# A change to a kernel

A Trainium2 kernel in raw Bass. Each change is traced through the code before it is run; then its result is given, and at the end why.

## The inputs

From the reference program:

~~~python
D_MODEL = 1024
BATCH = 1
SEQ = 512
DEPTH = 2
DEC_BATCH = 1
DEC_SEQ = 512
PAST_LEN = 128
GRID_W = 64
EPS = 1e-6
MLA_HEADS = 8
QK_NOPE = 64
QK_ROPE = 32
V_DIM = 64
Q_LORA = 256
KV_LORA = 256
ROPE_THETA = 10000.0
ATTN_BLOCK = 128
MLA_WIDTH = MLA_HEADS * V_DIM
NA_HEADS = 8
NA_DIM = 64
NA_WIN_H = 8
NA_WIN_W = 16
NA_WIDTH = NA_HEADS * NA_DIM
MIX0_WIDTH = MLA_WIDTH + NA_WIDTH
IN0_SIZES = (Q_LORA, KV_LORA, QK_ROPE, NA_WIDTH, NA_WIDTH, NA_WIDTH, MIX0_WIDTH)
IN0_WIDTH = sum(IN0_SIZES)
ML_HEADS = 4
ML_INNER = 2 * D_MODEL
ML_DIM = ML_INNER // ML_HEADS
ML_CONV = 5
QKV_BLOCK = 4
QKV_NB = ML_INNER // QKV_BLOCK
ML_CHUNK = 128
N_EVEN = (DEPTH + 1) // 2
N_ODD = DEPTH // 2
kernel_name = 'hybrid_mla_natten_mlstm_encoder'
~~~

The reference program's inputs, by name, type and shape:

~~~text
x_prompt: float32 [1, 512, 1024]
x_sample: float32 [1, 512, 1024]
c_prompt: float32 [1, 1024]
c_sample: float32 [1, 1024]
g_norm: float32 [2, 1024]
w_ada: float32 [2, 1024, 3072]
b_ada: float32 [2, 3072]
g_final: float32 [1024]
w_in0: float32 [1, 1024, 3104]
g_qlat: float32 [1, 256]
g_kvlat: float32 [1, 256]
w_uq: float32 [1, 256, 768]
w_ukv: float32 [1, 256, 1024]
na_rpb: float32 [1, 8, 15, 31]
w_out0: float32 [1, 1024, 1024]
w_in1: float32 [1, 1024, 4096]
conv_w: float32 [1, 5, 2048]
conv_b: float32 [1, 2048]
w_q: float32 [1, 512, 4, 4]
w_k: float32 [1, 512, 4, 4]
w_v: float32 [1, 512, 4, 4]
w_gate: float32 [1, 6144, 16]
b_gate: float32 [1, 16]
g_mh: float32 [1, 2048]
skip: float32 [1, 2048]
w_out1: float32 [1, 2048, 1024]
~~~

## The kernel

This version passes the check below. Parts that the changes do not touch are left out, as marked.

~~~python
import concourse.bass as bass
from concourse import mybir
F32 = mybir.dt.float32
F32R = mybir.dt.float32r
ALU = mybir.AluOpType
ACT = mybir.ActivationFunctionType
AX = mybir.AxisListType
P = 128
D = 1024
T = 512
G = 2
DC = D // P
TM = T // P
EPS = 1e-6
LAT = 256
HEADS = 8
NOPE, ROPE, VD = 64, 32, 64
QK = NOPE + ROPE
NA_D = 64
GRID_W = 64
ROWS = T // GRID_W
WIN_W = 16
INNER = 2048
IC = INNER // P
ML_H = 4
HC = IC // ML_H
ML_D = INNER // ML_H
TAPS = 5
NEG = -1e30
RPB_R, RPB_C = 15, 31
PADW = 128
BANDS = 14
VA = dict(c=(0, 16), gn=(16, 32), bada=(32, 80), gfin=(80, 88), gq=(88, 90), gkv=(90, 92), convb=(92, 108))
VB = dict(convw=(0, 80), gmh=(80, 96), skip=(96, 112))
CONST = {}
_at = 0
for _n, _w in (("ident", P), ("perm", P), ("ones", P), ("cos", T), ("sin", T), ("dmf", P), ("dmb", P),
               ("sel", 8 * P), ("band", GRID_W), ("blk", 32), ("mf", 1), ("mb", 1), ("eps", 1), ("one", 1), ("mhalf", 1)):
    CONST[_n] = (_at, _at + _w)
    _at += _w
CONST_W = _at
B_LAT, B_NAQK, B_NAV, B_KR = 0, 4, 12, 16
B_GATE, B_OUT0 = 17, 25
B_XM, B_Z, B_OUT1 = 33, 49, 65
B_END = 81
SLOTS = 3
PAIRS = 2
def trunk(nc, xs, vec_srcs, w_ada, w_in0, w_uq, w_ukv, rpb, w_out0, w_in1, w_q, w_k, w_v, w_gate, b_gate,
          w_out1, const_in, out):
    a_rows = nc.dram_tensor("a_rows", (2 * ML_H, T), F32, kind="Internal").ap()
    rpb_pad = nc.dram_tensor("rpb_pad", (HEADS * RPB_R, PADW), F32, kind="Internal").ap()
    sems = {}
    def sem(name):
        if name not in sems:
            sems[name] = nc.alloc_semaphore(name)
        return sems[name]
    free = [0]
    nc.alloc_sbuf_tensor("arena", [P, 53200], F32)
    arena_at = nc.sbuf_base - 4 * 53200
    def take(n, at=None):
        lo = free[0] if at is None else at
        if at is None:
            free[0] += (n + 7) // 8 * 8
        assert lo + n <= 53200, (lo, n)
        return nc.alloc_sbuf_tensor_at(f"at_{lo}_{n}", [P, n], F32, offset=arena_at + 4 * lo)[:, :]
    def chunks(ap, w):
        return ap.rearrange("p (c w) -> p c w", w=w)
    def take_r(name, n, at=None):
        lo = free[0] if at is None else at
        if at is None:
            free[0] += n
        assert lo + n <= 53200, (name, lo, n)
        return nc.alloc_sbuf_tensor_at(name, [P, n], F32R, offset=arena_at + 4 * lo)[:, :]
    const = take(CONST_W)
    def cst(name, rows=P):
        a, b = CONST[name]
        return const[0:rows, a:b]
    ident = cst("ident")
    vecA, vecB = take(P), take(P)
    mod = take(2 * 24 * G).rearrange("p (l c g) -> p l c g", l=2, g=G)
    scl = take(2 * DC * G).rearrange("p (l c g) -> p l c g", l=2, g=G)
    rsx = take(TM * G).rearrange("p (m g) -> p m g", g=G)
    rsg = take(TM)
    modg = take(2 * 24).rearrange("p (l c) -> p l c", l=2)
    sclg = take(2 * DC).rearrange("p (l c) -> p l c", l=2)
    bif = take(2)
    Gt = chunks(take(IC * P), P)
    BDv = chunks(take(IC * P), P)
    Weff = chunks(take(2 * IC * 40), 40)
    xT = chunks(take(DC * T), T)
    htmp_lo = free[0]
    htmp = chunks(take(2 * T), T)
    rstd = take(T)
    yrs = take(TM)
    warm = take(1)
    whi = take_r("w_hi", PAIRS * DC * P).rearrange("p (s k n) -> p s k n", s=PAIRS, k=DC)
    wlo = take_r("w_lo", PAIRS * DC * P).rearrange("p (s k n) -> p s k n", s=PAIRS, k=DC)
    ring_lo = free[0]
    wring = take(SLOTS * DC * P).rearrange("p (s k n) -> p s k n", s=SLOTS, k=DC)
    acc_lo = free[0]
    acc = take(T)
    LAYER = free[0]
    def at_layer():
        free[0] = LAYER
    at_layer()
    rowsA, rowsB = take(P), take(P)
    siluc = take(DC * G)
    padt = take(PADW)
    rpbt = take(32)
    Araw = take(3 * 64).rearrange("p (w c i) -> p w c i", w=3, i=4)
    X = take(3 * IC * P).rearrange("p (w c m) -> p w c m", w=3, m=P)
    wg = chunks(take(3 * IC * 16), 16)
    ada_w = chunks(take(4 * 3 * D), 3 * D)
    modrow = take(3 * D)
    x1 = chunks(take(D), D)
    xsq = htmp.rearrange("p c w -> p (c w)")
    ssx = take(TM * G).rearrange("p (m g) -> p m g", g=G)
    PROLOGUE_END = free[0]
    at_layer()
    uq = chunks(take(2 * 768), 768)
    ukv = chunks(take(2 * 1024), 1024)
    lat = chunks(take(4 * T), T)
    kr = take(T)
    Pt = chunks(take(3 * T, at=LAYER), T)
    PT = chunks(take(2 * T, at=LAYER + 3 * T), T)
    T2 = chunks(take(2 * 896, at=LAYER + 5 * T), 896)
    sb = chunks(take(2 * T, at=LAYER + 5 * T + 2 * 896), T)
    sq = chunks(take(2 * T), T)
    lnv = take(T)
    n_lo = free[0]
    naq = chunks(take(4 * T), T)
    nak = chunks(take(4 * T), T)
    nav = chunks(take(4 * T), T)
    k_lo = free[0]
    kcat = chunks(take(8 * T), T)
    vmla = chunks(take(4 * T), T)
    nmx = take(64)
    rsum = take(64)
    rinv = take(64)
    q_lo = free[0]
    qcat = chunks(take(8 * T), T)
    otok = chunks(take(4 * D), D)
    sg0 = chunks(take(2 * T, at=LAYER), T)
    otmp = chunks(take(2 * T, at=LAYER + 2 * T), T)
    o_lo = q_lo + 8 * T
    xin = chunks(take(4 * D, at=53200 - 4 * D), D)
    assert PROLOGUE_END <= 53200 - 4 * D
    t0 = chunks(take(3 * T, at=o_lo), T)
    t1 = chunks(take(3 * T, at=o_lo + 3 * T), T)
    lsq = chunks(take(4 * T, at=q_lo), T)
    dg = take(T, at=q_lo)
    navT = chunks(take(2 * T, at=n_lo + 3 * 4 * T + 8 * T), T)
    lnl = chunks(take(2 * T, at=q_lo + 4 * T), T)
    lrs = chunks(take(2 * T, at=q_lo + 6 * T), T)
    qpe = chunks(take(2 * T, at=o_lo + 6 * T), T)
    def pair(name, hi_at, lo_at, n=DC):
        return (chunks(take_r(name + "_hi", n * T, at=hi_at), T), chunks(take_r(name + "_lo", n * T, at=lo_at), T))
    h_A = pair("h_a", k_lo, o_lo)
    h_D = pair("h_d", n_lo, n_lo + DC * T)
    o_D = pair("o_d", n_lo + 2 * DC * T, q_lo)
    assert n_lo + 3 * DC * T <= q_lo
    at_layer()
    xm = chunks(take(IC * T), T)
    xc = chunks(take(IC * T), T)
    L1 = free[0]
    h_E = pair("h_e", L1, L1 + DC * T)
    free[0] = L1 + 2 * DC * T
    yconv = chunks(take(2 * T, at=free[0]), T)
    sq1 = chunks(take(2 * T), T)
    sg1 = chunks(take(2 * T), T)
    lnv1 = take(T)
    utmp = htmp
    u_H = pair("u_h", LAYER, LAYER + IC * T, n=IC)
    Vs = pair("v_g", L1, L1 + 4 * T, n=4)
    kks = pair("kk_g", L1 + 8 * T, L1 + 12 * T, n=4)
    pts = pair("pt_g", L1 + 8 * T, L1 + 12 * T, n=4)
    Pn = chunks(take(4 * T, at=L1 + 16 * T), T)
    gA = take(T, at=L1 + 20 * T)[0:8, :]
    xcs = pair("xc_g", L1 + 21 * T, L1 + 25 * T, n=4)
    assert L1 + 29 * T <= 53200
    Dm = chunks(take(4 * T, at=ring_lo), T)
    Am = chunks(take(2 * T, at=ring_lo + 4 * T), T)
    Abc = chunks(take(2 * T, at=htmp_lo), T)
    g_rows = [take(T, at=L1 + (16 + n) * T) for n in range(4)] + [take(T, at=ring_lo + n * T) for n in range(2)]
    free[0] = acc_lo
    cols = take(64).rearrange("p (m k r) -> p m k r", m=4, k=2)
    den = chunks(take(8), 2)
    bnst = take(4 * 6)
    mv = take(8).rearrange("p (m k) -> p m k", k=2)
    hrs = take(8)
    hln = take(8)
    yst = chunks(take(4 * D, at=LAYER), D)
    PS = [nc.alloc_psum_tensor(f"ps{n}", [P, T], F32) for n in range(8)]
    def ps(n):
        return PS[n][:, :]
    def va(name, n=0):
        return vecA[:, VA[name][0] + n:VA[name][0] + n + 1]
    def vb(name, n=0):
        return vecB[:, VB[name][0] + n:VB[name][0] + n + 1]
    def w_src(b):
        def cut(w, lo, n=P):
            return w[:, lo:lo + n].rearrange("(k p) n -> p k n", p=P)
        if b < B_NAQK:
            return cut(w_in0, b * P)
        if b < B_KR:
            return cut(w_in0, 544 + (b - B_NAQK) * P)
        if b == B_KR:
            return cut(w_in0, 512)
        if b < B_OUT0:
            return cut(w_in0, 2080 + (b - B_GATE) * P)
        if b < B_XM:
            return cut(w_out0, (b - B_OUT0) * P)
        if b < B_Z:
            return cut(w_in1, (b - B_XM) * P)
        if b < B_OUT1:
            return cut(w_in1, INNER + (b - B_Z) * P)
        j, half = divmod(b - B_OUT1, 2)
        return cut(w_out1[half * D:(half + 1) * D, :], j * P)
    streamed = [SLOTS]
    def first_weights(sp):
        for b in range(SLOTS):
# ... lines 222 to 248 left out
    ADA = 2 * DC
    with nc.Block() as block:
        @block.sync
        def _(sp):
            sp.dma_start(const, const_in[:, :]).then_inc(sem("p_const"), 16)
            for k, (tile, row, src) in enumerate(vec_srcs):
                t = rowsA if tile == 0 else rowsB
                n = src.shape[0]
                sp.wait_ge(sem("p_zero"), 2)
                sp.dma_start(t[row:row + n, :], src).then_inc(sem("p_rows"), 16)
            for m in range(TM):
                sp.dma_start(xin[:, m], xs[0, m * P:(m + 1) * P, :]).then_inc(sem("x_in"), 16)
            for b in range(ADA):
                l, k = divmod(b, DC)
                if b >= 4:
                    sp.wait_ge(sem("p_ada_used"), b - 3)
                sp.dma_start(ada_w[:, b % 4], w_ada[l, k * P:(k + 1) * P, :]).then_inc(sem(f"p_w{b % 4}"), 16)
            first_weights(sp)
# ... lines 267 to 345 left out
        def _(act):
            act.wait_ge(sem("p_vec"), 1)
            act.activation(siluc.rearrange("p (k g) -> p g k", g=G),
                           vecA[:, 0:16].rearrange("p (g k) -> p g k", g=G), ACT.Silu).then_inc(sem("p_silu"), 1)
            act.wait_ge(sem("x_in"), 16 * TM)
            for n in range(G * TM):
                g_, m = divmod(n, TM)
                if n:
                    act.wait_ge(sem("p_ssx"), n)
                if g_:
                    act.wait_ge(sem("p_x1"), 16 * (m + 1))
                act.activation(xsq, x1[:, 0] if g_ else xin[:, m], ACT.Square, accum_out=ssx[:, m, g_:g_ + 1])\
                    .then_inc(sem("p_ssx"), 1)
            for b in range(PAIRS):
                act_split_first(act, b)
# ... lines 361 to 437 left out
    def dve_h(dve, n, l, h):
        for c in range(DC + 1):
            if c < DC:
                if n == 0:
                    dve.wait_ge(sem("xT_copied"), c + 1)
                if c >= 2:
                    dve.wait_ge(sem("h_lo"), DC * n + c - 1)
                dve.scalar_tensor_tensor(htmp[:, c % 2], xT[:, c], sclg[:, l, c:c + 1], rstd, ALU.mult, ALU.mult)\
                    .then_inc(sem("h_scaled"), 1)
            if c >= 1:
# ... lines 448 to 453 left out
    def act_h(act, n, l, h, which=range(DC)):
# ... lines 455 to 479 left out
    with nc.Fori(0, G) as g:
        with nc.Block() as block:
            @block.sync
            def _(sp):
                stream_weights(sp, 3)
                for k in range(2):
                    for dst, w, a, e in ((uq[:, k, 0:512], w_uq, 0, NOPE), (uq[:, k, 512:768], w_uq, NOPE, QK),
                                         (ukv[:, k, 0:512], w_ukv, 0, NOPE), (ukv[:, k, 512:1024], w_ukv, NOPE, NOPE + VD)):
                        src = w[k * P:(k + 1) * P, :].rearrange("p (h d) -> p h d", h=HEADS)[:, :, a:e]
                        sp.dma_start(dst.rearrange("p (h d) -> p h d", h=HEADS), src).then_inc(sem("up_in"), 16)
                stream_weights(sp, B_GATE)
# ... lines 491 to 547 left out
            def dve_copy(o, i, s):
                return nc.vector.tensor_scalar(o, i, s, None, ALU.mult)
# ... lines 550 to 583 left out
            def act_x(act, c):
                act.wait_ge(sem("xT_full"), c + 1)
                act.activation(xT[:, c], ps(c % 4), ACT.Copy).then_inc(sem("xT_copied"), 1)
            @block.scalar
            def _(act):
                for c in range(3):
                    act_x(act, c)
                for c in range(DC):
                    if c + 3 < DC:
                        act_x(act, c + 3)
                    act_h(act, 0, 0, h_A, (c,))
                for b in range(B_GATE):
                    if b % 2:
                        act_split(act, b + PAIRS)
                        continue
                    if b == B_NAQK + 2:
                        for c in range(4):
                            act.wait_ge(sem("a_ev_dve" if c % 2 else "a_ev_act"), c // 2 + 1)
                            act.activation(lsq[:, c], lat[:, c], ACT.Square).then_inc(sem("lat_sq"), 1)
                    if b == B_NAV:
                        for n in range(2):
                            act.wait_ge(sem("lat_ms"), n + 1)
                            act.activation(lnl[:, n], ps(5 + n), ACT.Ln, bias=cst("eps"), scale=1.0 / LAT)\
                                .then_inc(sem("lat_ln"), 1)
                        for n in range(2):
                            act.wait_ge(sem("lat_ln"), n + 1)
                            act.activation(lrs[:, n], lnl[:, n], ACT.Exp, scale=-0.5).then_inc(sem("lat_rstd"), 1)
                    act.wait_ge(sem("blk_done"), b + 1)
                    if b >= B_NAV + 2:
                        evacuate_nav(act, act_copy, b - 2)
                    evacuate(act_copy, b).then_inc(sem("a_ev_act"), 1)
                    act_split(act, b + PAIRS)
        QS = QK ** -0.5
        J_KR, J_QPE, J_QN, J_QR, J_KN, J_V, J_END = 0, 1, 3, 7, 9, 13, 17
# ... lines 618 to 621 left out
            def _(act):
                for n in range(2):
                    act.wait_ge(sem("b_full"), J_QPE + n + 1)
                    act.activation(qpe[:, n], b_bank(J_QPE + n), ACT.Copy, scale=QS).then_inc(sem("b_act"), 1)
                for p in range(4):
                    act.wait_ge(sem("b_full"), J_QN + p + 1)
                    for e in range(2):
                        act.activation(qcat[0:64, 2 * p + e], b_bank(J_QN + p)[64 * e:64 * e + 64], ACT.Copy, scale=QS)\
                            .then_inc(sem("b_act"), 1)
                act.wait_ge(sem("b_kpe"), 1)
                for h in range(1, HEADS):
                    act.activation(kcat[64:96, h], kcat[64:96, 0], ACT.Copy).then_inc(sem("b_kpes"), 1)
            @block.vector
            def _(dve):
                dve.wait_ge(sem("b_full"), J_KR + 1)
                dve.tensor_tensor(t1[0:32, 2], b_bank(J_KR)[0:32], cst("sin", 32), ALU.mult).then_inc(sem("b_t1"), 1)
                dve.wait_ge(sem("b_t1"), 1)
                dve.wait_ge(sem("b_t0"), 1)
                dve.tensor_tensor(kcat[64:96, 0], t0[0:32, 2], t1[0:32, 2], ALU.add).then_inc(sem("b_kpe"), 1)
                for k in range(2):
                    dve.wait_ge(sem("b_full"), J_QR + k + 1)
                    dve.tensor_tensor(t1[:, k], b_bank(J_QR + k), cst("sin"), ALU.mult).then_inc(sem("b_t1"), 1)
                for h in range(HEADS):
                    k, lo = h // 4, 32 * (h % 4)
                    dve.wait_ge(sem("b_t1"), 2 + k)
                    dve.wait_ge(sem("b_t0"), 2 + k)
                    dve.tensor_tensor(qcat[64:96, h], t0[lo:lo + 32, k], t1[lo:lo + 32, k], ALU.add)\
                        .then_inc(sem("b_qr"), 1)
                for p in range(4):
                    dve.wait_ge(sem("b_full"), J_KN + p + 1)
                    for e in range(2):
                        dve.tensor_copy(kcat[0:64, 2 * p + e], b_bank(J_KN + p)[64 * e:64 * e + 64])\
                            .then_inc(sem("b_kn"), 1)
                for m in range(TM):
                    dve.wait_ge(sem("b_full"), J_V + m + 1)
                    dve.tensor_copy(vmla[:, m], b_bank(J_V + m)).then_inc(sem("b_v"), 1)
            @block.gpsimd
            def _(pool):
                pool.tensor_tensor(t0[0:32, 2], kr[0:32, :], cst("cos", 32), ALU.mult).then_inc(sem("b_t0"), 1)
                for k in range(2):
                    pool.wait_ge(sem("b_act"), k + 1)
                    pool.tensor_tensor(t0[:, k], qpe[:, k], cst("cos"), ALU.mult).then_inc(sem("b_t0"), 1)
            @block.sync
            def _(sp):
                sp.sem_clear(sem("x_in"))
                for name in ("w_first", "w_hi_first", "w_lo_first"):
                    sp.sem_clear(sem(name))
                stream_weights(sp, B_GATE)
# ... lines 670 to 702 left out
        UN = 2 * HEADS * TM
        with nc.Block() as block:
            SB = (0, 1, 6, 7)
            LT, LV = 2, 4
            @block.sync
            def _(sp):
                for h in range(HEADS):
                    if h >= 2:
                        sp.wait_ge(sem("c_bias"), TM * (h - 1))
                    for rr in range(2):
                        src = bass.AP(tensor=rpb_pad.tensor, offset=h * RPB_R * PADW + (1 - rr) * PADW,
                                      ap=[[1, GRID_W], [PADW, BANDS], [1, GRID_W]])
                        sp.dma_start(T2[64 * rr:64 * rr + 64, h % 2].rearrange("p (e k) -> p e k", k=GRID_W), src)\
                            .then_inc(sem(f"t2_in{h % 2}"), 16)
                stream_weights(sp, B_GATE)
            @block.gpsimd
            def _(pool):
                band = cst("band").unsqueeze(1).to_broadcast([P, BANDS, GRID_W])
                for h in range(HEADS):
                    pool.wait_ge(sem(f"t2_in{h % 2}"), 32 * (h // 2 + 1))
                    t = T2[:, h % 2].rearrange("p (e k) -> p e k", k=GRID_W)
                    pool.tensor_tensor(t, t, band, ALU.add).then_inc(sem("t2_ready"), 1)
# ... lines 725 to 790 left out
            def _(act):
                for i in range(UN + LT):
                    if i < UN:
                        act.wait_ge(sem("c_max"), i + 1)
                        if i >= 3:
                            act.wait_ge(sem("c_t"), i - 2)
                        src = ps(SB[i % 4]) if i < UN // 2 else sb[:, i % 2]
                        act.activation(Pt[:, i % 3], src, ACT.Exp, bias=nmx[:, i:i + 1],
                                       accum_out=rsum[:, i:i + 1]).then_inc(sem("c_exp"), 1)
                    if i >= LT:
                        j = i - LT
                        act.wait_ge(sem("c_t"), j + 1)
                        if j >= 2:
                            act.wait_ge(sem("c_pv"), j - 1)
                        act.activation(PT[:, j % 2], ps(2 + j % 2), ACT.Copy).then_inc(sem("c_ptc"), 1)
        def residual(n, b0, kblocks, src, l, sqb, src_ready):
            def on_pe(pe):
# ... lines 808 to 825 left out
                for m in range(TM):
                    for k, part in enumerate((acc, sqb[:, (DC - 1) % 2])):
                        last = pe.matmul(ps(0)[:, m:m + 1], part[:, m * P:(m + 1) * P], cst("ones")[:, 0:1],
                                         start=(k == 0), stop=(k == 1))
                last.then_inc(sem("ms_full"), 1)
            def on_dve(dve):
                for j in range(DC):
                    for q in range(kblocks):
                        dve_split(dve, b0 + kblocks * j + q + PAIRS)
                    dve.wait_ge(sem("blk_done"), b0 + kblocks * (j + 1))
                    dve.scalar_tensor_tensor(xT[:, j], ps(4 + j % 4), modg[:, l, 16 + j:17 + j], xT[:, j],
                                             ALU.mult, ALU.add).then_inc(sem("x_upd"), 1)
            def on_act(act):
                for j in range(DC):
# ... lines 840 to 842 left out
                    if j >= 2:
                        act.wait_ge(sem("sq_added"), (DC - 1) * (n - 1) + j - 1)
                    act.activation(sqb[:, j % 2], xT[:, j], ACT.Square).then_inc(sem("sq_done"), 1)
                    if l == 1:
                        act.wait_ge(sem("sq_done"), DC * l + j + 1)
                        act.activation(xT[:, j], xT[:, j], ACT.Copy, scale=va("gfin", j)).then_inc(sem("x_gfin"), 1)
            return on_pe, on_dve, on_act
        with nc.Block() as block:
            d_pe, d_dve, d_act = residual(1, B_OUT0, 1, o_D, 0, sq, "d_o")
            @block.sync
            def _(sp):
                stream_weights(sp, B_XM)
            @block.gpsimd
            def _(pool):
                pool_squares(pool, 1, sq)
            @block.tensor
            def _(pe):
                for c in range(DC):
                    if c >= 2:
                        pe.wait_ge(sem("d_tmp"), c - 1)
                    for m in range(TM):
                        pe.transpose(ps(c % 2)[:, m * P:(m + 1) * P], otok[:, m, c * P:(c + 1) * P], ident)
                    if c == 1:
                        pe_project_two(pe, B_GATE, (ps(2), ps(3)), h_D, 1)
                    if c >= 2:
                        pe_project(pe, B_GATE + c, ps(2 + c % 2), h_D)
                d_pe(pe)
            @block.scalar
            def _(act):
                act_h(act, 1, 0, h_D)
                for c in range(DC):
                    act.wait_ge(sem("blk_done"), B_GATE + c + 1)
                    act.activation(sg0[:, c % 2], ps(2 + c % 2), ACT.Silu).then_inc(sem("d_sg"), 1)
                    act_split(act, B_GATE + c + PAIRS)
                    act.wait_ge(sem("d_tmp"), c + 1)
                    act.activation(o_D[0][:, c], otmp[:, c % 2], ACT.Copy).then_inc(sem("d_hi"), 1)
                d_act(act)
            @block.vector
            def _(dve):
                dve_h(dve, 1, 0, h_D)
                for c in range(DC):
                    dve.wait_ge(sem("d_sg"), c + 1)
                    if c >= 2:
                        dve.wait_ge(sem("d_o"), c - 1)
                    dve.tensor_tensor(otmp[:, c % 2], ps(c % 2), sg0[:, c % 2], ALU.mult).then_inc(sem("d_tmp"), 1)
                    dve_split(dve, B_GATE + c + PAIRS)
                    dve.wait_ge(sem("d_hi"), c + 1)
                    dve.tensor_tensor(o_D[1][:, c], otmp[:, c % 2], o_D[0][:, c].bitcast(F32), ALU.subtract)\
                        .then_inc(sem("d_o"), 1)
                d_dve(dve)
        E_BANK, GATE_BANK = 4, 7
# ... lines 894 to 932 left out
        def pe_gates(pe, c):
            pe.wait_ge(sem("e_xc"), c + 1)
            for a, src in ((0, xc), (1, xm)):
                last = pe.matmul(ps(GATE_BANK)[0:40], Weff[:, 2 * c + a], src[:, c],
                                 start=(c == 0 and a == 0), stop=(c == IC - 1 and a == 1))
            if c == IC - 1:
                last.then_inc(sem("f_pre"), 1)
        def act_gates(act):
            act.wait_ge(sem("f_abs"), 1)
            act.activation(gE, gE, ACT.Exp, scale=-1.0).then_inc(sem("f_act"), 1)
            act.wait_ge(sem("f_act"), 1)
            act.activation(gE, gE, ACT.Ln, bias=cst("one", 8)).then_inc(sem("f_act"), 1)
        def act_floor(act):
            act.wait_ge(sem("f_bm"), 1)
            act.activation(gE, gE, ACT.Exp, scale=-1.0).then_inc(sem("f_fl"), 1)
        def dve_gates(dve, meanwhile, then):
            n = [0]
            def link(ins):
                n[0] += 1
                ins.then_inc(sem("f_dve"), 1)
                dve.wait_ge(sem("f_dve"), n[0])
            def blend(o, fwd, bwd):
                link(dve.tensor_scalar(o, fwd, cst("mf", 8), None, ALU.mult))
                link(dve.scalar_tensor_tensor(o, bwd, cst("mb", 8), o, ALU.mult, ALU.add))
            dve.memset(gOnes, 1.0)
            dve.wait_ge(sem("f_pre"), 1)
            link(dve.tensor_scalar(gF, ps(GATE_BANK)[32:40], bif[0:8, 1:2], None, ALU.add))
            dve.scalar_tensor_tensor(gE, gF, -1.0, gF, ALU.mult, ALU.max).then_inc(sem("f_abs"), 1)
            dve.tensor_scalar(gI, ps(GATE_BANK)[0:8], bif[0:8, 0:1], None, ALU.add).then_inc(sem("f_gI"), 1)
            meanwhile()
            dve.wait_ge(sem("f_gI"), 1)
            dve.wait_ge(sem("f_act"), 2)
            link(dve.scalar_tensor_tensor(gF, gF, 0.0, gE, ALU.min, ALU.subtract))
            dve.tensor_tensor_scan(gB, gOnes, gF, 0.0, ALU.mult, ALU.add)
            link(dve.tensor_tensor_scan(gR[:, ::-1], gOnes, gF[:, ::-1], 0.0, ALU.mult, ALU.add))
            blend(gB, gB, gR)
            link(dve.tensor_tensor(gA, gI, gB, ALU.subtract))
            dve.sem_inc(sem("f_a"), 1)
            dve.tensor_tensor_scan(gI, gOnes, gA, 0.0, ALU.mult, ALU.max)
            link(dve.tensor_tensor_scan(gR[:, ::-1], gOnes, gA[:, ::-1], 0.0, ALU.mult, ALU.max))
            blend(gI, gI, gR)
            dve.tensor_tensor(gE, gB, gI, ALU.add).then_inc(sem("f_bm"), 1)
            then()
            dve.wait_ge(sem("f_cols"), 1)
            src = ps(4)[:, 0:64].rearrange("p (m k r) -> p m k r", m=4, k=2)
            dve.tensor_scalar(cols[:, :, 0], src[:, :, 0], -1.0, None, ALU.mult).then_inc(sem("f_colc"), 1)
            dve.tensor_copy(cols[:, :, 1], src[:, :, 1]).then_inc(sem("f_colc"), 1)
        def reach(d, i):
            return (0, (i + 1) * P) if d == 0 else (i * P, T)
        with nc.Block() as block:
            @block.sync
            def _(sp):
                stream_weights(sp, B_Z - SLOTS)
                sp.wait_ge(sem("f_a"), 1)
                sp.dma_start(a_rows, gA).then_inc(sem("g_ar"), 16)
                sp.wait_ge(sem("g_ar"), 16)
                for h in range(ML_H):
                    if h == 0:
                        sp.wait_ge(sem("e_xc"), IC)
                    else:
                        sp.wait_ge(sem("g_D"), 14 * h)
                        sp.wait_ge(sem("g_Am"), 2 * h)
                    for d in range(2):
                        r = 4 * d + h
                        sp.dma_start(Abc[:, d], a_rows[r:r + 1, :].to_broadcast([P, T])).then_inc(sem("g_ab"), 16)
            @block.gpsimd
            def _(pool):
                def split_x(h, c):
                    n = h * HC + c
                    pool.wait_ge(sem("e_xc"), n + 1)
                    if h == 0 and c == 0:
                        pool.wait_ge(sem("h_hi"), 3 * DC)
                    if h > 0:
                        pool.wait_ge(sem("g_s"), 4 * h)
                    pool.tensor_copy(xcs[0][:, c], xc[:, n]).then_inc(sem("g_xh"), 1)
                    pool.wait_ge(sem("g_xh"), n + 1)
                    pool.tensor_tensor(xcs[1][:, c], xc[:, n], xcs[0][:, c].bitcast(F32), ALU.subtract)\
                        .then_inc(sem("g_xs"), 1)
                def masked(h):
                    pool.wait_ge(sem("g_ab"), 32 * (h + 1))
                    if h > 0:
                        pool.wait_ge(sem("g_D"), 14 * h)
                    else:
                        pool.wait_ge(sem("w_lo"), B_Z)
                    for d in range(2):
                        mask = cst("dmf" if d else "dmb").unsqueeze(1).to_broadcast([P, TM, P])
                        pool.tensor_tensor(chunks(Am[:, d], P), chunks(Abc[:, d], P), mask, ALU.subtract)\
                            .then_inc(sem("g_Am"), 1)
                def norm_factors(h, m):
                    n = 4 * h + m
                    pool.wait_ge(sem("g_mv"), n + 1)
                    pool.tensor_scalar(hln[:, m:m + 1], mv[:, m, 1:2], cst("eps"), None, ALU.add).then_inc(sem("g_ln"), 1)
                    pool.wait_ge(sem("g_ln"), n + 1)
                    pool.tensor_tensor(hrs[:, m:m + 1], hln[:, m:m + 1], cst("mhalf"), ALU.pow).then_inc(sem("g_rp"), 1)
                    pool.wait_ge(sem("g_rp"), n + 1)
                    pool.tensor_scalar(hrs[:, 4 + m:5 + m], mv[:, m, 0:1], hrs[:, m:m + 1], -1.0, ALU.mult, ALU.mult)\
                        .then_inc(sem("g_rs"), 1)
                for c in range(HC):
                    split_x(0, c)
                masked(0)
                for c in range(HC):
                    split_x(1, c)
                masked(1)
                for h in range(ML_H):
                    for c in range(HC):
                        if h + 2 < ML_H:
                            split_x(h + 2, c)
                        norm_factors(h, c)
                    for c in range(HC):
                        n = h * HC + c
                        pool.wait_ge(sem("g_kf"), n + 1)
                        pool.tensor_scalar(xc[:, n], xc[:, n], vb("skip", n), 1.0, ALU.mult, ALU.mult)\
                            .then_inc(sem("g_skx"), 1)
                    if h + 2 < ML_H:
                        masked(h + 2)
            @block.tensor
            def _(pe):
                def keys(h):
                    for c in range(HC):
                        n = h * HC + c
                        if h == 1:
                            pe.wait_ge(sem("f_gI"), 1)
                        elif h > 1:
                            pe.wait_ge(sem("g_hn"), 4 * (h - 2) + c + 1)
                        pe.wait_ge(sem("e_xc"), n + 1)
                        pe.matmul(ps(c + (4 if h else 0)), Gt[:, n], xc[:, n], start=True, stop=True)\
                            .then_inc(sem("g_kf"), 1)
                def token_values(h):
                    for n in range(TM):
                        if h == 0:
                            pe.wait_ge(sem("g_kk"), n + 1)
                        elif h + 1 < ML_H:
                            pe.wait_ge(sem("g_kk"), 4 * (h + 1) + n + 1)
                        else:
                            pe.wait_ge(sem("g_hn"), 4 * (h - 1) + n + 1)
                        o = ps(n + (4 if h else 0))
                        for c in range(HC):
                            last = pe.matmul(o[:, c * P:(c + 1) * P], xm[:, h * HC + c, n * P:(n + 1) * P],
                                             BDv[:, h * HC + c], start=True, stop=True)
                        last.then_inc(sem("g_vf"), 1)
                def scores(h):
                    pe.wait_ge(sem("g_kk"), 4 * h + 4)
                    pe.wait_ge(sem("g_xs"), 4 * h + 4)
                    for i in range(TM):
                        if h == 0:
                            pe.wait_ge(sem("g_v"), i + 1)
                        else:
                            pe.wait_ge(sem("g_P"), 8 * (h - 1) + 2 * (i + 1))
                        for c in range(HC):
                            last = three(pe, ps(i), (xcs[0][:, c, i * P:(i + 1) * P], xcs[1][:, c, i * P:(i + 1) * P]),
                                         (kks[0][:, c], kks[1][:, c]), c == 0, c == HC - 1)
                        last.then_inc(sem("g_s"), 1)
                def gate_columns():
                    pe.wait_ge(sem("f_fl"), 1)
                    pe.wait_ge(sem("g_kk"), 4 + 1)
                    for m in range(TM):
                        pe.transpose(ps(4)[:, 16 * m:16 * m + 8], gI[:, m * P:(m + 1) * P], ident[0:8, 0:8])
                        last = pe.transpose(ps(4)[:, 16 * m + 8:16 * m + 16], gE[:, m * P:(m + 1) * P], ident[0:8, 0:8])
                    last.then_inc(sem("f_cols"), 1)
                def turn(h):
                    pe.wait_ge(sem("g_Pn"), 4 * h + 4)
                    for s in range(TM):
                        if h == 0:
                            pe.wait_ge(sem("g_kk"), 4 + s + 1)
                            pe.wait_ge(sem("f_colc"), 2)
                        else:
                            pe.wait_ge(sem("g_u"), 4 * (h - 1) + s + 1)
                        for i in range(TM):
                            last = pe.transpose(ps(4 + s)[:, i * P:(i + 1) * P], Pn[:, i, s * P:(s + 1) * P], ident)
                        last.then_inc(sem("g_t"), 1)
                def values(h):
                    pe.wait_ge(sem("g_v"), 4 * h + 4)
                    pe.wait_ge(sem("g_pt"), 4 * h + 4)
                    for m in range(TM):
                        for s in range(TM):
                            last = three(pe, ps(4 + m), (pts[0][:, s, m * P:(m + 1) * P], pts[1][:, s, m * P:(m + 1) * P]),
                                         (Vs[0][:, s], Vs[1][:, s]), s == 0, s == TM - 1)
                        last.then_inc(sem("g_num"), 1)
                def back(h):
                    pe.wait_ge(sem("g_hn"), 4 * h + 4)
                    for c in range(HC):
                        if h + 1 < ML_H:
                            pe.wait_ge(sem("g_v"), 4 * (h + 1) + c + 1)
                        for m in range(TM):
                            last = pe.transpose(ps(4 + c)[:, m * P:(m + 1) * P],
                                                xm[:, h * HC + m, c * P:(c + 1) * P], ident)
                        last.then_inc(sem("g_tr"), 1)
                pe_up(pe)
                keys(0)
                token_values(0)
                pe_gates(pe, IC - 2)
                pe_gates(pe, IC - 1)
                scores(0)
                keys(1)
                gate_columns()
                for h in range(ML_H):
                    if h + 1 < ML_H:
                        scores(h + 1)
                    turn(h)
                    values(h)
                    if h + 2 < ML_H:
                        keys(h + 2)
                    if h + 1 < ML_H:
                        token_values(h + 1)
                    back(h)
            @block.scalar
            def _(act):
                def hi_keys(h):
                    for c in range(HC):
                        act.wait_ge(sem("g_kf"), 4 * h + c + 1)
                        if h == 0 and c == 0:
                            act.wait_ge(sem("blk_done"), B_Z)
                        if h == 1 and c == 0:
                            act.wait_ge(sem("g_s"), 4)
                        act.activation(kks[0][:, c], ps(c + (4 if h else 0)), ACT.Copy).then_inc(sem("g_kh"), 1)
                def hi_values(h):
                    for n in range(TM):
                        act.wait_ge(sem("g_vf"), 4 * h + n + 1)
                        act.activation(Vs[0][:, n], ps(n + (4 if h else 0)), ACT.Copy).then_inc(sem("g_vh"), 1)
                def decay(h, i):
                    if i == 0:
                        act.wait_ge(sem("g_Am"), 2 * h + 2)
                    if h == 0 and i == 0:
                        act.wait_ge(sem("f_colc"), 2)
                    if 4 * h + i >= 2:
                        act.wait_ge(sem("g_Pn"), 4 * h + i - 1)
                    for d in range(2):
                        a = cols[:, i, 0, 4 * d + h:4 * d + h + 1]
                        sl = Dm[:, 2 * (i % 2) + d]
                        act.activation(sl[:, i * P:(i + 1) * P], Am[:, d, i * P:(i + 1) * P], ACT.Exp, bias=a)\
                            .then_inc(sem("g_D"), 1)
                        lo, hi = (0, i * P) if d == 0 else ((i + 1) * P, T)
                        if hi > lo:
                            act.activation(sl[:, lo:hi], Abc[:, d, lo:hi], ACT.Exp, bias=a).then_inc(sem("g_D"), 1)
                def normalise(h, m):
                    act.wait_ge(sem("g_rs"), 4 * h + m + 1)
                    act.activation(xm[:, h * HC + m], ps(4 + m), ACT.Identity, bias=hrs[:, 4 + m:5 + m],
                                   scale=hrs[:, m:m + 1]).then_inc(sem("g_hn"), 1)
                act_up(act)
                hi_keys(0)
                act_gates(act)
                hi_values(0)
                act_floor(act)
                hi_keys(1)
                for i in range(TM):
                    decay(0, i)
                for h in range(ML_H):
                    for s in range(TM):
                        act.wait_ge(sem("g_t"), 4 * h + s + 1)
                        act.activation(pts[0][:, s], ps(4 + s), ACT.Copy).then_inc(sem("g_ph"), 1)
                    for i in range(TM):
                        if h + 1 < ML_H:
                            decay(h + 1, i)
                        normalise(h, i)
                    if h + 2 < ML_H:
                        hi_keys(h + 2)
                    if h + 1 < ML_H:
                        hi_values(h + 1)
            @block.vector
            def _(dve):
                dves = [0]
                def link(ins):
                    dves[0] += 1
                    ins.then_inc(sem("g_dve"), 1)
                    dve.wait_ge(sem("g_dve"), dves[0])
                def lo_keys(h):
                    for c in range(HC):
                        dve.wait_ge(sem("g_kh"), 4 * h + c + 1)
                        dve.tensor_tensor(kks[1][:, c], ps(c + (4 if h else 0)), kks[0][:, c].bitcast(F32), ALU.subtract)\
                            .then_inc(sem("g_kk"), 1)
                def lo_values(h):
                    for n in range(TM):
                        dve.wait_ge(sem("g_vh"), 4 * h + n + 1)
                        dve.tensor_tensor(Vs[1][:, n], ps(n + (4 if h else 0)), Vs[0][:, n].bitcast(F32), ALU.subtract)\
                            .then_inc(sem("g_v"), 1)
                def weights(h, i):
                    n = 4 * h + i
                    dve.wait_ge(sem("g_s"), n + 1)
                    dve.wait_ge(sem("g_D"), 14 * h + (3, 7, 11, 14)[i])
                    sl = [Dm[:, 2 * (i % 2) + d] for d in range(2)]
                    for d in range(2):
                        lo, hi = reach(d, i)
                        dve.scalar_tensor_tensor(sl[d][:, lo:hi], ps(i)[:, lo:hi], ML_D ** -0.5, sl[d][:, lo:hi],
                                                 ALU.mult, ALU.mult, accum_out=den[:, i, d:d + 1]).then_inc(sem("g_P"), 1)
                    dve.wait_ge(sem("g_P"), 2 * n + 2)
                    floor = cols[:, i, 1].rearrange("p (d r) -> p d r", d=2)[:, :, h]
                    r = den[:, i]
                    t = hln[:, 4:6]
                    link(dve.scalar_tensor_tensor(t, r, -1.0, floor, ALU.mult, ALU.max))
                    link(dve.tensor_tensor(r, r, t, ALU.max))
                    link(dve.reciprocal(r, r))
                    if h > 0 and i == 0:
                        dve.wait_ge(sem("g_t"), 4 * h)
                    lo, hi = i * P, (i + 1) * P
                    ins = dve.tensor_scalar(Pn[:, i, 0:hi], sl[0][:, 0:hi], r[:, 0:1], None, ALU.mult)
                    if hi < T:
                        dve.tensor_scalar(Pn[:, i, hi:T], sl[1][:, hi:T], r[:, 1:2], None, ALU.mult)
                    link(ins)
                    dve.scalar_tensor_tensor(Pn[:, i, lo:hi], sl[1][:, lo:hi], r[:, 1:2], Pn[:, i, lo:hi],
                                             ALU.mult, ALU.add).then_inc(sem("g_Pn"), 1)
                def stats(h, m):
                    dve.wait_ge(sem("g_num"), 4 * h + m + 1)
                    link(dve.bn_stats(bnst[:, 6 * m:6 * m + 6], ps(4 + m)))
                    if h > 0:
                        dve.wait_ge(sem("g_rs"), 4 * (h - 1) + m + 1)
                    dve.bn_aggr(mv[:, m], bnst[:, 6 * m:6 * m + 6]).then_inc(sem("g_mv"), 1)
                dve_up(dve)
                lo_keys(0)
                dve_gates(dve, lambda: lo_values(0), lambda: lo_keys(1))
                for i in range(TM):
                    weights(0, i)
                for h in range(ML_H):
                    for s in range(TM):
                        dve.wait_ge(sem("g_ph"), 4 * h + s + 1)
                        dve.tensor_tensor(pts[1][:, s], ps(4 + s), pts[0][:, s].bitcast(F32), ALU.subtract)\
                            .then_inc(sem("g_pt"), 1)
                    for i in range(TM):
                        if h + 1 < ML_H:
                            weights(h + 1, i)
                        stats(h, i)
                    if h + 2 < ML_H:
                        lo_keys(h + 2)
                    if h + 1 < ML_H:
                        lo_values(h + 1)
                    for c in range(HC):
                        n = h * HC + c
                        dve.wait_ge(sem("g_tr"), n + 1)
                        dve.wait_ge(sem("g_skx"), n + 1)
                        dve.scalar_tensor_tensor(xc[:, n], ps(4 + c), vb("gmh", n), xc[:, n], ALU.mult, ALU.add)\
                            .then_inc(sem("g_u"), 1)
        with nc.Block() as block:
            h_pe, h_dve, h_act = residual(2, B_OUT1, 2, u_H, 1, sq1, "h_u")
            @block.sync
            def _(sp):
                stream_weights(sp, B_END)
                sp.wait_ge(sem("blk_done"), B_OUT1)
                for m in range(TM):
                    sp.dma_start(xin[:, m], xs[G - 1, m * P:(m + 1) * P, :]).then_inc(sem("x_in"), 16)
                sp.wait_ge(sem("w_lo"), B_END - PAIRS)
                first_weights(sp)
                done_with(sp, ("a_", "b_", "c_", "d_", "e_", "f_", "g_", "lat_", "nav_", "xT_", "rs_", "dg_", "t2_", "up_"))
            @block.gpsimd
            def _(pool):
                pool_squares(pool, 2, sq1)
            @block.tensor
            def _(pe):
                for c in range(IC):
                    if c >= 3:
                        pe.wait_ge(sem("h_sg"), c - 2)
                    if c == 0:
                        pe_project_two(pe, B_Z, (ps(1), ps(2)), h_E, 3)
                    if c >= 2:
                        pe_project(pe, B_Z + c, ps(1 + c % 3), h_E)
                h_pe(pe)
            @block.scalar
            def _(act):
                act_h(act, 3, 1, h_E)
                for c in range(IC):
                    act.wait_ge(sem("blk_done"), B_Z + c + 1)
                    act.activation(sg1[:, c % 2], ps(1 + c % 3), ACT.Silu).then_inc(sem("h_sg"), 1)
                    act_split(act, B_Z + c + PAIRS)
                    act.wait_ge(sem("h_tmp"), c + 1)
                    act.activation(u_H[0][:, c], utmp[:, c % 2], ACT.Copy).then_inc(sem("h_uhi"), 1)
                h_act(act)
            @block.vector
            def _(dve):
                dve_h(dve, 3, 1, h_E)
                for c in range(IC):
                    dve.wait_ge(sem("h_sg"), c + 1)
                    if c >= 2:
                        dve.wait_ge(sem("h_u"), c - 1)
                    dve.tensor_tensor(utmp[:, c % 2], xc[:, c], sg1[:, c % 2], ALU.mult).then_inc(sem("h_tmp"), 1)
                    dve_split(dve, B_Z + c + PAIRS)
                    dve.wait_ge(sem("h_uhi"), c + 1)
                    dve.tensor_tensor(u_H[1][:, c], utmp[:, c % 2], u_H[0][:, c].bitcast(F32), ALU.subtract)\
                        .then_inc(sem("h_u"), 1)
                h_dve(dve)
        with nc.Block() as block:
            def bank(n):
                return ps(1 + n % 7)
            @block.scalar
            def _(act):
                act.activation(warm, cst("one"), ACT.Ln).then_inc(sem("warm"), 1)
                act.wait_ge(sem("ms_full"), 2)
                act.activation(lnv1[:, 0:TM], ps(0)[:, 0:TM], ACT.Ln, bias=cst("eps"), scale=1.0 / D)\
                    .then_inc(sem("i_ln"), 1)
                act.wait_ge(sem("i_ln"), 1)
                act.activation(yrs, lnv1[:, 0:TM], ACT.Exp, scale=-0.5).then_inc(sem("i_rs"), 1)
                act.wait_ge(sem("i_rs"), 1)
                for m in range(TM):
                    act.wait_ge(sem("i_full"), 2 * m + 1)
                    act.activation(yst[:, m, 0:T], bank(2 * m), ACT.Copy, scale=yrs[:, m:m + 1])\
                        .then_inc(sem("i_ev_act"), 1)
                    if m < PAIRS:
                        act_split_first(act, m)
            @block.vector
            def _(dve):
                dve.wait_ge(sem("i_rs"), 1)
                for m in range(TM):
                    dve.wait_ge(sem("i_full"), 2 * m + 2)
                    dve.tensor_scalar(yst[:, m, T:D], bank(2 * m + 1), yrs[:, m:m + 1], None, ALU.mult)\
                        .then_inc(sem("i_ev_dve"), 1)
                    if m < PAIRS:
                        dve_split_first(dve, m)
            @block.tensor
            def _(pe):
                for n in range(2 * TM):
                    if n >= 7:
                        pe.wait_ge(sem("i_ev_act"), 1)
                    m, half = divmod(n, 2)
                    for c in range(4):
                        last = pe.transpose(bank(n)[:, c * P:(c + 1) * P], xT[:, 4 * half + c, m * P:(m + 1) * P], ident)
                    last.then_inc(sem("i_full"), 1)
            @block.sync
            def _(sp):
                done_with(sp, ("w_in", "w_hi", "w_lo", "blk_", "h_", "x_", "sq_", "modg", "ln_", "rstd_"))
                for m in range(TM):
                    sp.wait_ge(sem("i_ev_act"), m + 1)
                    sp.wait_ge(sem("i_ev_dve"), m + 1)
                    sp.dma_start(out[bass.ds(g, 1), m * P:(m + 1) * P, :].rearrange("a p d -> p (a d)"), yst[:, m])\
                        .then_inc(sem("y_out"), 16)
                sp.wait_ge(sem("y_out"), 16 * TM)
                sp.wait_ge(sem("x_in"), 16 * TM)
                sp.wait_ge(sem("w_first"), 16 * SLOTS)
        done_with(nc.sync, ("",))
        nc.all_engine_barrier()
def constants():
# ... lines 1360 to 1374 left out
    put("cos", np.tile(np.cos(ang).T, (8, 1)))
    put("sin", np.tile(np.sin(ang).T, (8, 1)))
# ... lines 1377 to 1393 left out
def kernel(**inputs):
# ... lines 1395 to 1411 left out
    t = {k: nc.dram_tensor(k, v.shape, F32, kind="ExternalInput").ap() for k, v in arrays.items()}
    out = nc.dram_tensor("out", (G, T, D), F32, kind="ExternalOutput").ap()
# ... lines 1414 to 1423 left out
~~~

## The check

Each version is built for the chip and then run in the instruction-level simulator with its race detector on. The run must end, and the outputs must be finite and agree with the reference within bounds. A version can fail by a data race, a semaphore race, a deadlock, NaN or inf, wrong values, a read of memory that it has not written, or a refusal by the build. The simulator fills memory that was never written with NaN and refuses most reads of bytes that still belong to an earlier tile.

## Change 1, to the kernel above

~~~diff
--- before.py
+++ after.py
@@ -48,6 +48,7 @@
 def trunk(nc, xs, vec_srcs, w_ada, w_in0, w_uq, w_ukv, rpb, w_out0, w_in1, w_q, w_k, w_v, w_gate, b_gate,
           w_out1, const_in, out):
     a_rows = nc.dram_tensor("a_rows", (2 * ML_H, T), F32, kind="Internal").ap()
+    x_kept = nc.dram_tensor("x_kept", (P, DC * T), F32, kind="Internal").ap()
     rpb_pad = nc.dram_tensor("rpb_pad", (HEADS * RPB_R, PADW), F32, kind="Internal").ap()
     sems = {}
     def sem(name):
@@ -87,6 +88,7 @@
     Gt = chunks(take(IC * P), P)
     BDv = chunks(take(IC * P), P)
     Weff = chunks(take(2 * IC * 40), 40)
+    xT_lo = free[0]
     xT = chunks(take(DC * T), T)
     htmp_lo = free[0]
     htmp = chunks(take(2 * T), T)
@@ -173,7 +175,7 @@
     u_H = pair("u_h", LAYER, LAYER + IC * T, n=IC)
     Vs = pair("v_g", L1, L1 + 4 * T, n=4)
     kks = pair("kk_g", L1 + 8 * T, L1 + 12 * T, n=4)
-    pts = pair("pt_g", L1 + 8 * T, L1 + 12 * T, n=4)
+    pts = pair("pt_g", xT_lo, xT_lo + 4 * T, n=4)
     Pn = chunks(take(4 * T, at=L1 + 16 * T), T)
     gA = take(T, at=L1 + 20 * T)[0:8, :]
     xcs = pair("xc_g", L1 + 21 * T, L1 + 25 * T, n=4)
@@ -982,6 +984,7 @@
         with nc.Block() as block:
             @block.sync
             def _(sp):
+                sp.dma_start(x_kept, xT.rearrange("p c w -> p (c w)")).then_inc(sem("x_out"), 16)
                 stream_weights(sp, B_Z - SLOTS)
                 sp.wait_ge(sem("f_a"), 1)
                 sp.dma_start(a_rows, gA).then_inc(sem("g_ar"), 16)
@@ -995,6 +998,8 @@
                     for d in range(2):
                         r = 4 * d + h
                         sp.dma_start(Abc[:, d], a_rows[r:r + 1, :].to_broadcast([P, T])).then_inc(sem("g_ab"), 16)
+                sp.wait_ge(sem("g_num"), 4 * ML_H)
+                sp.dma_start(xT.rearrange("p c w -> p (c w)"), x_kept).then_inc(sem("x_back"), 16)
             @block.gpsimd
             def _(pool):
                 def split_x(h, c):
@@ -1035,15 +1040,15 @@
                 masked(1)
                 for h in range(ML_H):
                     for c in range(HC):
-                        if h + 2 < ML_H:
-                            split_x(h + 2, c)
-                        norm_factors(h, c)
-                    for c in range(HC):
                         n = h * HC + c
                         pool.wait_ge(sem("g_kf"), n + 1)
                         pool.tensor_scalar(xc[:, n], xc[:, n], vb("skip", n), 1.0, ALU.mult, ALU.mult)\
                             .then_inc(sem("g_skx"), 1)
+                    for c in range(HC):
+                        norm_factors(h, c)
                     if h + 2 < ML_H:
+                        for c in range(HC):
+                            split_x(h + 2, c)
                         masked(h + 2)
             @block.tensor
             def _(pe):
@@ -1070,10 +1075,10 @@
                             last = pe.matmul(o[:, c * P:(c + 1) * P], xm[:, h * HC + c, n * P:(n + 1) * P],
                                              BDv[:, h * HC + c], start=True, stop=True)
                         last.then_inc(sem("g_vf"), 1)
-                def scores(h):
+                def scores(h, part):
                     pe.wait_ge(sem("g_kk"), 4 * h + 4)
                     pe.wait_ge(sem("g_xs"), 4 * h + 4)
-                    for i in range(TM):
+                    for i in part:
                         if h == 0:
                             pe.wait_ge(sem("g_v"), i + 1)
                         else:
@@ -1122,14 +1127,18 @@
                 token_values(0)
                 pe_gates(pe, IC - 2)
                 pe_gates(pe, IC - 1)
-                scores(0)
+                scores(0, range(TM))
                 keys(1)
                 gate_columns()
                 for h in range(ML_H):
                     if h + 1 < ML_H:
-                        scores(h + 1)
+                        scores(h + 1, (0, 1))
                     turn(h)
+                    if h + 1 < ML_H:
+                        scores(h + 1, (2,))
                     values(h)
+                    if h + 1 < ML_H:
+                        scores(h + 1, (3,))
                     if h + 2 < ML_H:
                         keys(h + 2)
                     if h + 1 < ML_H:
@@ -1177,12 +1186,20 @@
                 for i in range(TM):
                     decay(0, i)
                 for h in range(ML_H):
+                    if h + 1 < ML_H:
+                        decay(h + 1, 0)
+                        decay(h + 1, 1)
+                    if h == 0:
+                        act.wait_ge(sem("x_out"), 16)
                     for s in range(TM):
                         act.wait_ge(sem("g_t"), 4 * h + s + 1)
                         act.activation(pts[0][:, s], ps(4 + s), ACT.Copy).then_inc(sem("g_ph"), 1)
-                    for i in range(TM):
-                        if h + 1 < ML_H:
-                            decay(h + 1, i)
+                    if h + 1 < ML_H:
+                        decay(h + 1, 2)
+                    normalise(h, 0)
+                    if h + 1 < ML_H:
+                        decay(h + 1, 3)
+                    for i in range(1, TM):
                         normalise(h, i)
                     if h + 2 < ML_H:
                         hi_keys(h + 2)
@@ -1246,10 +1263,17 @@
                         dve.wait_ge(sem("g_ph"), 4 * h + s + 1)
                         dve.tensor_tensor(pts[1][:, s], ps(4 + s), pts[0][:, s].bitcast(F32), ALU.subtract)\
                             .then_inc(sem("g_pt"), 1)
-                    for i in range(TM):
-                        if h + 1 < ML_H:
-                            weights(h + 1, i)
-                        stats(h, i)
+                    if h + 1 < ML_H:
+                        weights(h + 1, 0)
+                        weights(h + 1, 1)
+                    stats(h, 0)
+                    stats(h, 1)
+                    if h + 1 < ML_H:
+                        weights(h + 1, 2)
+                    stats(h, 2)
+                    stats(h, 3)
+                    if h + 1 < ML_H:
+                        weights(h + 1, 3)
                     if h + 2 < ML_H:
                         lo_keys(h + 2)
                     if h + 1 < ML_H:
@@ -1296,6 +1320,7 @@
                 h_act(act)
             @block.vector
             def _(dve):
+                dve.wait_ge(sem("x_back"), 16)
                 dve_h(dve, 3, 1, h_E)
                 for c in range(IC):
                     dve.wait_ge(sem("h_sg"), c + 1)
~~~

### Trace

1. Hunks in order.
 - `x_kept`: a new DRAM tensor (128, 4096).
 - `xT_lo` records the arena offset of `xT` and takes no space.
 - `pts` moves from the `kks` bytes (L1+8T, L1+12T) onto `xT`.
 - SP: a DMA `xT`→`x_kept` (`x_out`) opens the mLSTM block. A DMA back (`x_back`) follows `wait_ge(sem("g_num"), 4 * ML_H)`.
 - Pool: the skip products come first, then four `norm_factors`, then `split_x(h+2)` and `masked(h+2)`.
 - PE: `scores(h+1)` is cut into rows (0,1), 2 and 3 around `turn` and `values`.
 - ACT: `decay(h+1, 0/1)` precedes the `pts` copies, 2 and 3 come later; a wait on `x_out` is added.
 - DVE: `weights(h+1, ·)` and `stats(h, ·)` are re-interleaved.
 - Next block: DVE waits on `x_back` before `dve_h(dve, 3, ...)`.

2. Shapes. `pts` needs 2·4·T = 4096 words, and `xT` has DC·T = 8·512 = 4096, so hi covers chunks 0–3 and lo 4–7 exactly. Both DMA sides are [128, 4096] F32 between SBUF and DRAM, with contiguous rows of 16 KiB. Operand types of the matmuls are unchanged, since `pair` still gives F32R. Nothing here is illegal.

3. Is the save of `xT` ordered after the residual's writes? It opens a block without a wait. Those writes are in the preceding `nc.Block`, and the code leans on that boundary elsewhere: the first two `T2` DMAs cover bytes of `ukv`, at LAYER+2560 on, without a wait, after the block that uses `ukv`. The boundary carries this order too.

4. May `pts` overwrite `xT` too early? ACT does `act.wait_ge(sem("x_out"), 16)` at h=0 before its first `pts[0]` write, and 16 is the full DMA count. DVE writes `pts[1]` after `g_ph`, hence after that wait. Reads of `xT` in `dve_up` are unseen, but the first copy waits `g_t` 1, from `turn(0)`, which needs `g_Pn` 4 from DVE after `dve_up(dve)`. So DVE's reads are covered. `act_up` precedes `decay(0, ·)` on ACT, whose `g_D` DVE awaits before `g_Pn` 4, so the same chain covers it. The hidden bodies are not guessed further.

5. Restore. SP waits `g_num` 16, the last group of `values(3)`. The Trainium skill's TensorE page says matmuls start and complete in program order, so all reads of `pts` are over. Does SP know that `x_kept` is written? `g_num` follows `g_pt`, which follows `g_ph`, which follows ACT's `x_out` wait: ordered by the chain. The next block's DVE waits `x_back` 16 before its `xT` reads. In `residual`, the printed ACT reads of `xT` include the square; its wait falls in omitted lines, but the DVE updates feeding it come after the new wait.

6. PE against DVE and ACT at h=0. `scores(1,(0,1))` needs `g_kk` 8, `g_xs` 8, `g_P` 2 and 4: `lo_keys(1)`, `split_x(1)` and `weights(0, ·)` all run before the loops. `turn(0)` needs `g_Pn` 4. ACT's `decay(1,0)` needs `g_Am` 4 and `g_Pn` 3; `decay(1,1)` needs `g_Pn` 4. `masked(1)` needs `g_D` 14, given by `decay(0, ·)`. ACT then copies `pts`, and DVE finishes `g_pt` 4. `scores(1,2)` needs `g_P` 6, already there, and `values(0)` runs.

7. DVE next: `weights(1,0)` needs `g_s` 5, `g_D` 17, `g_t` 4; `weights(1,1)` needs `g_s` 6 and `g_D` 21. Both decays precede the copies. `stats(0,0)` and `stats(0,1)` need `g_num` 1, 2. `weights(1,2)` needs `g_s` 7 and `g_D` 25: `decay(1,2)` waits `g_Pn` 5 only and stands before `normalise(0,0)`. Then `normalise(0,0)` needs `g_rs` 1, and `decay(1,3)` needs `g_Pn` 6, from `weights(1,1)`. `weights(1,3)` needs `g_s` 8 (PE after `values(0)`) and `g_D` 28. No cycle appears.

8. Pool at h=0: the skips wait `g_kf` 1–4, long done. `norm_factors(0,0..3)` wait `g_mv` 1–4; stats 2 and 3 precede `weights(1,3)`. `split_x(2)` waits `g_s` 8, which PE reaches before `keys(2)`. `masked(2)` needs `g_D` 28, `g_ab` 96, and SP waits `g_D` 28, `g_Am` 4. So `decay(2,0)`, now ahead of the copies of h=1 and wanting `g_Am` 6 and `g_Pn` 7, is fed entirely from trip 0.

9. Does an early skip spoil `xc`? `split_x(h)` for the same head comes earlier on Pool: heads 0 and 1 before the loop, 2 in trip 0, 3 in trip 1. Pool's own waits in between, on `g_xh` and `g_ln`, cover those reads; the core map keeps each partition on its own core, so cross-core staleness does not arise. `keys(h)` reads are done by `g_kf`. `pe_gates` for chunks 14 and 15 stands before `keys(3)` on PE; the earlier calls lie in omitted code, so that part cannot be shown. Head 3's skip waits `g_kf` 13–16.

10. Does `hi_keys(2)` overwrite `kks` while `scores(1,3)` still reads? Formerly `stats(0,3)` followed all weights, giving ACT `g_s` 8 by a chain; now `stats(0,3)` precedes `weights(1,3)`, so that chain gives only 7. What remains is `act.wait_ge(sem("g_kf"), 9)`, incremented by `keys(2)`, issued after `scores(1,3)`. In-order completion of matmuls makes it sufficient. `xcs` is guarded by the explicit `g_s` 8.

11. Recycling. `Dm`: `decay(1,2)` reuses slots 0 and 1 after `g_Pn` 5, `decay(1,3)` slots 2 and 3 after 6, `decay(2,0)` after 7. Scores banks: `scores(2,0)` waits `g_P` 10, `weights(1,0)`. Banks 4–7: `values` follows `g_pt`, `keys(2)` follows `g_hn`. `Pn`: `weights(1,0)` waits `g_t` 4. `hrs`: `values(1)` lies behind `keys(2)`, which awaited `g_hn` 1–4, so `norm_factors(1, ·)` cannot overtake a normalise.

12. Middle and last trips. At h=1, `scores(2)` needs `g_kk` 12, given at the end of DVE's trip 0; `turn(1)` needs `g_u` 1–4 from `back(0)`. At h=2, `token_values(3)` waits `g_hn` 9–12. At h=3 every guarded part vanishes: turn, values, stats 0–3, normalise 0–3, `back(3)`. `g_num` reaches 16 and SP finishes.

13. Second g trip. `x_out` and `x_back` match the prefix "x_" in the last block, two blocks after the waits on `x_out` and one after that on `x_back`; `done_with` itself is unseen. A later save into `x_kept` follows the earlier restore, which DVE awaited.

14. Weighing: no fault follows from printed lines. The riskiest access is `hi_keys(h+2)` into `kks` beside the last score row, closed by `g_kf` from a later matmul; next is `pts` over `xT`, closed by `x_out` 16 and `x_back` 16. The forecast is that the version should pass.

Verdict before the run: it passes the check (chance of passing: 85 in 100).

### Result

The version passed the check. It also gave the right result on a Trainium2 chip.

## Why change 1 passed

A near version failed with a data race:

~~~text
RaceCondition: Single-core race (core 0)
WRITE(pt_g_hi_134) without proper synchronization with prior op READ(kk_g_hi_132) which is PE instruction #2251, but this WRITE is only synchronized with PE instructions through #2236.
Prior Instruction I-5282 :  PE Matmult out=[dt.float32@ps2_set:[[512, 128], [1, 512]]] in=[dt.float32r@kk_g_hi_132_set:[[2048, 128], [1, 512]], dt.float32r@xc_g_lo_139_set+256:[[2048, 128], [1, 128]]] start_tensor_calc=False stop_tensor_calc=False tile_size=(128, 128) tile_position=(0, 0) 
[cut]
~~~

From that version to this one:

~~~diff
--- before.py
+++ after.py
@@ -49,4 +49,5 @@
           w_out1, const_in, out):
     a_rows = nc.dram_tensor("a_rows", (2 * ML_H, T), F32, kind="Internal").ap()
+    x_kept = nc.dram_tensor("x_kept", (P, DC * T), F32, kind="Internal").ap()
     rpb_pad = nc.dram_tensor("rpb_pad", (HEADS * RPB_R, PADW), F32, kind="Internal").ap()
     sems = {}
@@ -88,4 +89,5 @@
     BDv = chunks(take(IC * P), P)
     Weff = chunks(take(2 * IC * 40), 40)
+    xT_lo = free[0]
     xT = chunks(take(DC * T), T)
     htmp_lo = free[0]
@@ -174,5 +176,5 @@
     Vs = pair("v_g", L1, L1 + 4 * T, n=4)
     kks = pair("kk_g", L1 + 8 * T, L1 + 12 * T, n=4)
-    pts = pair("pt_g", L1 + 8 * T, L1 + 12 * T, n=4)
+    pts = pair("pt_g", xT_lo, xT_lo + 4 * T, n=4)
     Pn = chunks(take(4 * T, at=L1 + 16 * T), T)
     gA = take(T, at=L1 + 20 * T)[0:8, :]
@@ -983,4 +985,5 @@
             @block.sync
             def _(sp):
+                sp.dma_start(x_kept, xT.rearrange("p c w -> p (c w)")).then_inc(sem("x_out"), 16)
                 stream_weights(sp, B_Z - SLOTS)
                 sp.wait_ge(sem("f_a"), 1)
@@ -996,4 +999,6 @@
                         r = 4 * d + h
                         sp.dma_start(Abc[:, d], a_rows[r:r + 1, :].to_broadcast([P, T])).then_inc(sem("g_ab"), 16)
+                sp.wait_ge(sem("g_num"), 4 * ML_H)
+                sp.dma_start(xT.rearrange("p c w -> p (c w)"), x_kept).then_inc(sem("x_back"), 16)
             @block.gpsimd
             def _(pool):
@@ -1185,4 +1190,6 @@
                         decay(h + 1, 0)
                         decay(h + 1, 1)
+                    if h == 0:
+                        act.wait_ge(sem("x_out"), 16)
                     for s in range(TM):
                         act.wait_ge(sem("g_t"), 4 * h + s + 1)
@@ -1314,4 +1321,5 @@
             @block.vector
             def _(dve):
+                dve.wait_ge(sem("x_back"), 16)
                 dve_h(dve, 3, 1, h_E)
                 for c in range(IC):
~~~

The easiest break is splitting `scores(h + 1, ...)` around `turn(h)`. In the kernel before the change, all of `scores(h+1)` stood before `turn(h)` on PE. ACT's wait on `g_t` therefore covered every read of `kks`, and `pts` could reuse those bytes. With `scores(h + 1, (2,))` after `turn(h)`, `g_t` no longer covers row 2, and row 3 comes later still.

The near version kept `pts` at L1+8T and L1+12T. Its message shows a WRITE to `pt_g_hi` against a PE READ of `kk_g_hi`, with output in `ps2` and `xc_g_lo` at +256. That is row 2 (2·128), chunk 0. ACT was ordered only through PE #2236, while the read was #2251. The writer is ACT's copy into `pts[0]` after `g_t`, the only printed write to that tensor.

This version places `pts` at `xT_lo`, so late score rows share no bytes with it. The borrowed `xT` is saved to `x_kept`. `act.wait_ge(sem("x_out"), 16)` holds the first overwrite, `wait_ge(sem("g_num"), 4 * ML_H)` holds the restore until the last `values`, and `x_back` 16 holds `dve_h`.

The rule: a semaphore wait covers only PE work up to the increment it meets. The message shows this directly; the Trainium skill's TensorE page adds that matmuls complete in order.

The trace in hindsight. The forecast was right. Steps 4 and 5 closed the borrowing of `xT` by `x_out` 16, `g_num` 16 and `x_back` 16; step 10 closed `hi_keys(2)`'s write of `kks` by `g_kf` 9. What the trace never stated is why `pts` had to leave `kks`: rows 2 and 3 now read it after `turn(h)`, so `g_t` would not protect them.

One false step. Step 9: "so that part cannot be shown". The left-out calls of `pe_gates` run in `pe_up(pe)`, which precedes `keys(0)` on PE, so `g_kf` covers earlier `pe_gates` reads. The other recounted values (`g_D` 17, 21, 25, 28; `g_P` 10; `g_Pn` 7) hold.

Steps 4 and 13 left `act_up`, `dve_up` and `done_with` unseen; the pass settles those for the simulator, and the chip run gave the right result.

To carry over. When part of a producer's or reader's work is moved past the instruction whose semaphore another engine waits on, recheck every buffer that shares bytes with the moved reads. If a buffer is moved onto borrowed space instead, check that the save, the first overwrite, the last read and the restore are each ordered, by a wait or, as for the save here, by a block boundary.
